# A change to a kernel

A Trainium2 kernel in raw Bass. Each change is traced through the code before it is run; then its result is given, and at the end why.

## The inputs

From the reference program:

~~~python
D_MODEL = 1024
BATCH = 1
SEQ = 512
DEPTH = 1
DEC_BATCH = 8
DEC_SEQ = 16
PAST_LEN = 512
CHUNK = 64
N_MEM = 256
EPS = 1e-6
GDN_HEADS = 4
GDN_DK = 128
GDN_DV = 128
GDN_CONV = 4
GDN_QK = GDN_HEADS * GDN_DK
GDN_V = GDN_HEADS * GDN_DV
GDN_CONV_DIM = 2 * GDN_QK + GDN_V
SC_DIM = 256
SC_GROUPS = 4
SC_CONV = 3
SB_HEADS = 4
SB_DH = 64
SB_W = SB_HEADS * SB_DH
SB_BLOCK = 128
D_MIX = GDN_V + SC_DIM + SB_W
IN_SIZES = (GDN_QK, GDN_QK, GDN_V, GDN_V, GDN_HEADS, GDN_HEADS,
            SC_DIM, SC_DIM, SC_DIM, SB_W, SB_W, SB_W)
D_IN = 2 * GDN_QK + 2 * GDN_V + 2 * GDN_HEADS + 3 * SC_DIM + 3 * SB_W
MEM_HEADS = 4
MEM_DH = 128
MEM_W = MEM_HEADS * MEM_DH
D_FF = 2816
FFN_CONV = 3
kernel_name = "hybrid_streaming_encoder_step"
F32 = jnp.float32
~~~

The reference program's inputs, by name, type and shape:

~~~text
x_prompt: float32 [1, 512, 1024]
x_sample: float32 [8, 16, 1024]
mem_prompt: float32 [1, 256, 1024]
state_gdn: float32 [1, 8, 4, 128, 128]
cache_gdn_conv: float32 [1, 8, 3, 1536]
cache_sc_conv: float32 [1, 8, 2, 256]
cache_sb_k: float32 [1, 8, 512, 4, 64]
cache_sb_v: float32 [1, 8, 512, 4, 64]
cache_mem_k: float32 [1, 8, 256, 4, 128]
cache_mem_v: float32 [1, 8, 256, 4, 128]
cache_ffn_conv: float32 [1, 8, 2, 2816]
norm_mix_g: float32 [1, 1024]
w_in: float32 [1, 1024, 3592]
gdn_conv_w: float32 [1, 4, 1536]
gdn_A_log: float32 [1, 4]
gdn_dt_bias: float32 [1, 4]
gdn_norm_g: float32 [1, 128]
sc_conv_w: float32 [1, 3, 256]
sc_norm_g: float32 [1, 256]
sb_norm_g: float32 [1, 256]
w_mix_out: float32 [1, 1024, 1024]
norm_mem_g: float32 [1, 1024]
mem_in_norm_g: float32 [1, 1024]
w_mq: float32 [1, 1024, 512]
w_mk: float32 [1, 1024, 512]
w_mv: float32 [1, 1024, 512]
mq_norm_g: float32 [1, 128]
mk_norm_g: float32 [1, 128]
w_mo: float32 [1, 512, 1024]
norm_ffn_g: float32 [1, 1024]
w_gate: float32 [1, 1024, 2816]
w_up: float32 [1, 1024, 2816]
ffn_conv_w: float32 [1, 3, 2816]
w_down: float32 [1, 2816, 1024]
~~~

## The kernel

This version passes the check below. Parts that the changes do not touch are left out, as marked.

~~~python
import concourse.bass as bass
from concourse import mybir
from contextlib import ExitStack
F32 = mybir.dt.float32
F32R = mybir.dt.float32r
ALU = mybir.AluOpType
ACT = mybir.ActivationFunctionType
AX = mybir.AxisListType
P = 128
D_MODEL, SEQ, DEC_BATCH, DEC_SEQ, PAST_LEN = 1024, 512, 8, 16, 512
KD = D_MODEL // P
TOK = SEQ + DEC_BATCH * DEC_SEQ
PT = SEQ // P
NT = TOK // P
HALF = TOK // 2
N_MEM, EPS = 256, 1e-6
HEADS, DK = 4, 128
GDN_DIM = 3 * HEADS * DK
SC_DIM, SB_W, SB_DH = 256, 256, 64
# ... lines 20 to 24 left out
CKCOL = SCOL + 3 * SC_DIM + SB_W
PAD = 3
NEG = -1.0e30
# ... lines 28 to 33 stand in the diff
              ("dtb", 4), ("alog", 4))
LANE_AT = {}
LANES = 0
# ... lines 37 to 41 left out
ARENA = 16512
R0 = ARENA
R1 = R0 + NT * D_MODEL * 4
# ... lines 45 to 47 left out
CQ = R3 + 16 * TOK * 4
KT = CQ + 2 * TOK * 4
YB = KT + 2 * TOK * 4
TILE = 2048
# ... lines 52 to 54 left out
def hybrid_step(nc, A, O):
    ctx = ExitStack()
    with ctx:
        at_r5 = [R5]
        def at(name, shape, offset, dt=F32):
            return nc.alloc_sbuf_tensor_at(name, shape, dt, offset=offset)
        def keep(name, shape, dt=F32):
            n = 4
            for s in shape[1:]:
                n *= s
            t = at(name, shape, at_r5[0], dt)
            at_r5[0] += (n + 31) // 32 * 32
            return t
        def sem(name):
            return ctx.enter_context(nc.semaphore(name))
        def spread(ap, axis, shape):
            return ap.unsqueeze(axis).to_broadcast(shape)
        xres = at("xres", [P, NT, D_MODEL], R0)
        mhi = at("mhi", [P, KD, N_MEM], R0, F32R)
        mlo = at("mlo", [P, KD, N_MEM], R0 + KD * N_MEM * 4, F32R)
        scr = [at(f"scr{n}", [P, HEADS, P], R0 + 2048 * n) for n in range(10)]
        att_a = [at(f"att_a{n}", [P, 640], R0 + 5152 * n) for n in range(DEEP)]
        att_m = [at(f"att_m{n}", [P, 648], R0 + 5152 * n + 2560) for n in range(DEEP)]
# ... lines 78 to 81 left out
        SLOT = (EARLY, EARLY + 4096, EARLY + 8192, R0 + 5152 * DEEP, RF, RF + 4096,
                R3 + 12 * TOK * 4, R3 + 12 * TOK * 4 + 4096)
        kTs = [at(f"kTs{n}", [P, 2, 512], SLOT[(0, 1, 4, 5)[n % 4]]) for n in range(DEC_BATCH)]
        vraw = [at(f"vraw{n}", [P, 4, 256], SLOT[(2, 3, 6, 7)[n % 4]]) for n in range(DEC_BATCH)]
        qbl = at("qbl", [P, 2, DEC_BATCH, 32], EARLY + 12288)
        ovs = [at(f"ovs{n}", [P, P], EARLY + 14336 + 512 * n) for n in range(2)]
# ... lines 88 to 94 stand in the diff
        kmT = [at(f"kmT{n}", [P, HEADS, N_MEM], EARLY + 4096 * n if n < 3 else R5 + 3328 + 4096 * (n - 3) if n < 5
                  else R1 + 4096 * (n - 5)) for n in range(DEC_BATCH)]
        vmask = [at(f"vmask{n}", [P, DEC_BATCH, P], R5 + 4096 * n) for n in range(2)]
        apart_q, apart_w = [at("apart_q", [P, 2, HEADS, P], R1), at("apart_w", [P, 2, HEADS, P], R1 + 2 * TILE)]
        smp_vn, smp_o = [at(f"smp{n}", [P, HEADS, P], R1 + TILE * (4 + n)) for n in range(2)]
        rsrc = [[at(f"rsrc{n}{m}", [P, HEADS, P], CQ + TILE * (2 * n + m)) for m in range(2)] for n in range(2)]
        sqG = [at(f"sqG{n}", [P, TOK], CQ + TOK * 4 * n) for n in range(2)]
        rG = [at(f"rG{n}", [P, TOK], KT + TOK * 4 * n) for n in range(2)]
# ... lines 103 to 113 left out
        cq = at("cq", [P, 2, TOK], CQ)
        yb = at("yb", [P, 2, TOK], YB)
        kT = at("kT", [P, 2, TOK], KT)
# ... lines 117 to 130 left out
        qz = [at(f"qz{n}", [P, HEADS, P], R3 + 51200 + TILE * n) for n in range(2)]
        oms = at("oms", [P, HEADS, P], R3 + 51200)
        pz = [at(f"pz{n}", [P, HEADS, 2, P], RF + 2 * TILE * n) for n in range(2)]
        act = at("act", [P, FT, TOK], R3)
        first_hi, first_lo = [at(f"first_{n}", [P, FIRST, TOK], EARLY + FIRST * TOK * 4 * i, F32R) for i, n in enumerate(("hi", "lo"))]
        ckv = keep("ckv", [P, NT, 512])
        yc = keep("yc", [P, 2, TOK])
        scC = at("scC", [P, 2, TOK], at_r5[0] - 2 * TOK * 4)
        mkout = at("mkout", [P, 2, 512], at_r5[0] - 2 * TOK * 4)
        memkT = keep("memkT", [P, HEADS, N_MEM])
        memv = keep("memv", [P, 2, 512])
        at_cb = at_r5[0]
        cb = [keep(f"cb{n}", [P, 672]) for n in range(2)]
        smp_v, smp_kb, smp_kd = [at(f"smp_{n}", [P, HEADS, P], o) for n, o in
                                 (("v", at_cb), ("kb", at_cb + 2688), ("kd", RF + 3 * TILE))]
        xn3 = [at(f"xn3{n}", [P, D_MODEL], at_r5[0] - 2 * 2688 - 4096 * (2 - n)) for n in range(2)]
        junk3 = at("junk3", [P, D_MODEL], at_r5[0] - 2 * 2688)
        ident = keep("ident", [P, P])
        ones = keep("ones", [P, P])
        uptri = keep("uptri", [P, P])
        up16 = keep("up16", [P, P])
# ... lines 152 to 157 stand in the diff
        own8 = keep("own8", [P, DEC_BATCH])
        w8hi = keep("w8hi", [P, KD, 8], F32R)
        w8lo = keep("w8lo", [P, KD, 8], F32R)
        lanes = keep("lanes", [P, LANES])
        epsc = keep("epsc", [P, 1])
        nA = keep("nA", [P, HEADS])
# ... lines 164 to 170 left out
        stat = keep("stat", [P, 3, 40])
        mstat = keep("mstat", [P, 4, NT, HEADS])
        gba = keep("gba", [P, NT, 8])
        beta = keep("beta", [P, NT, HEADS])
        gdec = keep("gdec", [P, NT, HEADS])
        gtmp = keep("gtmp", [P, 4, NT, HEADS])
        gcs = keep("gcs", [P, NT, 3, HEADS])
        kdec = keep("kdec", [P, NT, HEADS])
        bege = keep("bege", [P, NT, HEADS])
        etot = keep("etot", [P, NT, HEADS])
        etotS = keep("etotS", [P, HEADS, DEC_BATCH])
        cst = keep("cst", [P, 12, 27])
        scst = keep("scst", [P, 2, 18])
# ... lines 184 to 188 left out
        bank = [ctx.enter_context(nc.psum_tensor(f"bank{b}", [P, 512], F32)) for b in range(8)]
        bank_full = [sem(f"bank_full{b}") for b in range(8)]
        bank_free = [sem(f"bank_free{b}") for b in range(8)]
        w_loaded = [sem(f"w_loaded{n}") for n in range(3)]
        s = {n: sem(n) for n in (
# ... lines 194 to 200 stand in the diff
            *[f"mv_loaded{n}" for n in range(DEC_BATCH)], "om_hi", "qz_ready", "ffn_conv", "ffn_silu", "ahi_ready",
            "alo_ready", "out_sb", "out_mk", "out_mv", "out_rows", "out_frows", "out_pstate", "out_sstate",
            "out_y", "dve_chain", "act_chain", "pool_chain")}
        def flat(t):
            return t[:, :, :].rearrange("p a b -> p (a b)")
        def quad(b):
            return bank[b][:, :].rearrange("p (a b) -> p a b", a=4)
        def conv_s(t):
            return t[:, PAD + SEQ:PAD + SEQ + DEC_BATCH * (PAD + DEC_SEQ)].rearrange("p (b t) -> p b t", b=DEC_BATCH)
        def apart(t, n):
            return t.rearrange("p a (b c t) -> p a b c t", b=DEC_BATCH // 2, c=2)[:, :, :, n, :]
# ... lines 212 to 217 stand in the diff
            return qkvz[:, f, :] if f < 4 else yb[:, f - 4, :] if f < 6 else yc[:, f - 6, :]
        def dest1(n, mem, x):
# ... lines 220 to 229 left out
        def filled(eng, key):
            b, n = use[key]
            eng.wait_ge(bank_full[b], n)
            return b
        def evacuated(eng, key):
            b, n = use[key]
            eng.wait_ge(bank_free[b], n)
# ... lines 237 to 279 left out
        TILES_AT = [list(range(NT)) if l < SAMPLE_LEVELS else list(range(PT)) for l in range(LEVELS)]
        GN = (4, 5, 6, 7, 0, 1, 2, 3)
# ... lines 282 to 284 left out
        FIRST_EVENT = 3
        EVENT_AT = {FIRST_EVENT + e * (len(UNITS) - 1 - FIRST_EVENT) // (EVENTS - 1): e for e in range(EVENTS)}
# ... lines 287 to 293 stand in the diff
            T = nc.tensor
            def take(key, long=False, at=None):
                at = "long" if long else at or ring[0]
                b = rings[at][ring_at[at] % len(rings[at])]
                ring_at[at] += 1
                turns[b] += 1
                use[key] = (b, turns[b])
                if turns[b] > 1:
                    pe.wait_ge(bank_free[b], turns[b] - 1)
                return b
            def done(ins, key):
                ins.then_inc(bank_full[use[key][0]], 1)
# ... lines 306 to 326 left out
            def across_half(name, i, h):
                lo_cut(pe, i)
                wh, wl = wv(whi, i), wv(wlo, i)
                hs = slice(h * HALF, (h + 1) * HALF)
                for c in range(2):
                    b = take((name, c, h))
                    for k in range(KD):
                        cs = slice(c * P, (c + 1) * P)
# ... lines 335 to 341 left out
            def unit(name, i, c, h, at="bulk"):
# ... lines 343 to 345 left out
                hs, cs = slice(h * HALF, (h + 1) * HALF), slice(c * P, (c + 1) * P)
# ... lines 347 to 355 left out
            def fill():
                unit(*next(fills), at="few")
            def down(name, half, blks, left, tiles, ready=None, behind=lambda i: None):
# ... lines 359 to 362 left out
                for i in blks:
                    lo_cut(pe, i)
                    wh, wl = wv(whi, i), wv(wlo, i)
                    for kk in range(blocks[i][1]):
                        if ready:
                            ready(half, k)
                        hi, lo = left(half, k)
# ... lines 370 to 447 left out
            def values(n):
# ... lines 449 to 467 left out
                for b2 in range(2):
                    pe.wait_ge(s[f"vc_loaded{2 * x + b2}"], 16)
# ... lines 470 to 524 left out
            for t in range(NT):
                ins = T.transpose(bank[b][:, 8 * t:8 * t + 8], gT[0:8, t * P:(t + 1) * P], ident[0:8, 0:8])
            done(ins, ("gates", 2))
            def turn_keys():
                for t in range(NT):
                    evacuated(pe, ("ck", 0, t))
                for hp in range(2):
                    for g, ts in enumerate(((0, 1, 2, 3), (4,))):
                        b = take(("kT", hp, g))
                        for j, t in enumerate(ts):
                            ins = T.transpose(bank[b][:, j * P:(j + 1) * P], ckv[:, t, hp * P:(hp + 1) * P], ident[:, :])
# ... lines 536 to 538 left out
            for u, (name, i, c, h) in enumerate(UNITS):
# ... lines 540 to 542 left out
                if u not in EVENT_AT:
                    continue
# ... lines 545 to 564 left out
            fill()
            fill()
            for c in range(8):
                squares(c)
                if c in (3, 7):
                    fill()
            pe.wait_ge(s["gates"], 1)
            def decay_rows(i):
# ... lines 573 to 578 left out
                done(T.matmul(bank[b][:, :], ones[:, :], flat(rsrc[i % 2][0]), start=True, stop=True), ("grow", i))
            decay_rows(0)
            pe.wait_ge(s["l2_done"], 8)
            for i in range(NT):
                tt = slice(i * P, (i + 1) * P)
# ... lines 584 to 593 left out
                                   start=True, stop=True)
                done(ins, ("qk", i))
                pe.wait_ge(s["rhs_ready"], 2 * i + 2)
# ... lines 597 to 612 stand in the diff
                    b = take((name, i))
# ... lines 614 to 645 stand in the diff
                b = take(("wT", i))
                kb = smp_kb if i == PT else scr[2 + i % 2]
                for h in range(HEADS):
                    ins = T.matmul(bank[b][:, h * P:(h + 1) * P], kb[:, h, :], XT[i][:, h, :], start=True, stop=True)
# ... lines 650 to 656 left out
            def by_sample(b, h, left):
                for b2 in range(2):
                    for p in range(DEC_BATCH // 2):
                        r = slice(32 * p, 32 * p + 32)
                        ins = T.matmul(bank[b][r, h * P:(h + 1) * P], left[:, b2, h, r], stS[:, 2 * p + b2, h, :],
                                       start=False, stop=(b2 == 1))
                return ins
            def sample_new():
# ... lines 665 to 668 left out
                for h in range(HEADS):
                    T.matmul(bank[b][:, h * P:(h + 1) * P], XT[PT][:, h, :], smp_v[:, h, :], start=True, stop=False)
# ... lines 671 to 680 left out
            def turn_sample_out():
                evacuated(pe, ("o", PT))
                b = take(("oT", 0))
                for h in range(HEADS):
                    ins = T.transpose(bank[b][:, h * P:(h + 1) * P], smp_o[:, h, :], ident[:, :])
# ... lines 686 to 696 left out
            turn_vk(1)
            for i in range(PT):
                tt = slice(i * P, (i + 1) * P)
# ... lines 700 to 704 left out
                for h in range(HEADS):
                    o = bank[b][:, h * P:(h + 1) * P]
                    ins = T.matmul(o, XT[i][:, h, :], scr[i % 2][:, h, :], start=True, stop=(i == 0))
                    if i > 0:
                        ins = T.matmul(o, scr[6 + i % 2][:, h, :], stP[(i - 1) % 2][:, h, :], start=False, stop=True)
# ... lines 710 to 714 left out
                vn = scr[8 + i % 2]
                b = take(("dS", i))
                for h in range(HEADS):
                    ins = T.matmul(bank[b][:, h * P:(h + 1) * P], scr[4 + i % 2][:, h, :], vn[:, h, :],
# ... lines 719 to 879 left out
        def _(sp):
# ... lines 881 to 908 left out
            def load_v(bt):
                D(vraw[bt][:, :, :], A["cache_sb_v"][bt].rearrange("(j p) c -> p j c", p=P)).then_inc(s[f"vc_loaded{bt}"], 16)
# ... lines 911 to 987 left out
            for half in range(2):
                for t in range(NT):
                    evacuated(sp, ("dn", half, t))
                    c = slice(512 * half, 512 * half + 512)
# ... lines 992 to 997 left out
        def _(pool):
            G = nc.gpsimd
            chain = [0]
            def link(ins):
                chain[0] += 1
# ... lines 1003 to 1008 stand in the diff
                channel_multiplier=1).then_inc(s["ident_ready"], 1)
            def cut_lo(i):
                pool.wait_ge(s["w_hi_ready"], i + 1)
                G.tensor_tensor(wv(wlo, i), wv(wraw, i), wv(whi, i).bitcast(F32), ALU.subtract)\
# ... lines 1013 to 1016 left out
            G.tensor_tensor(w8lo[:, :, :], w8raw[:, :, :], w8hi[:, :, :].bitcast(F32), ALU.subtract)\
# ... lines 1018 to 1020 left out
            for t, v in ((ones, 1.0), (negm, NEG), (newm, 0.0), (own8, 1.0), (same16, 1.0)):
                G.memset(t[:, :], v)
            link(G.memset(same64[:, :], 1.0))
            sel(out=uptri[:, :], in_=ones[:, :], compare_op=ALU.is_ge, fill=0.0, base=0, pattern=[[1, P]],
                channel_multiplier=-1)
            sel(out=negm[:, :], in_=negm[:, :], compare_op=ALU.is_ge, fill=0.0, base=0, pattern=[[1, P]],
                channel_multiplier=-1)
            sel(out=own8[:, :], in_=own8[:, :], compare_op=ALU.is_ge, fill=0.0, base=0, pattern=[[-DEC_SEQ, DEC_BATCH]],
# ... lines 1029 to 1031 left out
            link(sel(out=s16, in_=s16, compare_op=ALU.is_ge, fill=0.0, base=0, pattern=grid, channel_multiplier=1))
            link(sel(out=s16, in_=s16, compare_op=ALU.is_ge, fill=0.0, base=DEC_SEQ - 1,
                     pattern=[[DEC_SEQ, DEC_BATCH], [0, DEC_SEQ]], channel_multiplier=-1))
            s64 = same64[:, :].rearrange("p (a b) -> p a b", a=2)
            link(sel(out=s64, in_=s64, compare_op=ALU.is_ge, fill=0.0, base=0, pattern=[[-64, 2], [0, 64]],
                     channel_multiplier=1))
            link(sel(out=s64, in_=s64, compare_op=ALU.is_ge, fill=0.0, base=63, pattern=[[64, 2], [0, 64]],
                     channel_multiplier=-1))
            sel(out=own8[:, :], in_=own8[:, :], compare_op=ALU.is_ge, fill=0.0, base=DEC_SEQ - 1,
                pattern=[[DEC_SEQ, DEC_BATCH]], channel_multiplier=-1)
            G.tensor_copy(lmask[:, 0, :], ident[:, :])
            for l in range(1, LEVELS):
                m = 1 << l
                v = lmask[:, l, :].rearrange("p (a b) -> p a b", b=m)
                u = uptri[:, :].rearrange("p (a b) -> p a b", b=m)
                ins = sel(out=v, in_=u, compare_op=ALU.is_ge, fill=0.0, base=0, pattern=[[-m, P // m], [0, m]],
                          channel_multiplier=1)
            link(ins)
            link(G.tensor_copy(up16[:, :], lmask[:, 4, :]))
# ... lines 1051 to 1056 stand in the diff
            link(G.tensor_copy(newm[0:64, 96:112], newi[0:64, 0:16]))
            link(G.tensor_copy(newm[64:P, 112:128], newi[64:P, 0:16]))
            G.tensor_scalar(newi[:, :], newm[:, :], -1.0, 1.0, ALU.mult, ALU.add).then_inc(s["consts"], 1)
            def decays(i):
                pool.wait_ge(s["dt_ready"], i + 1)
                if i >= 2:
                    pool.wait_ge(s["lt_ready"], i - 1)
                G.tensor_tensor(scr[8 + i % 2][:, :, :], scr[4 + i % 2][:, :, :],
                                spread(tri(i)[:, :], 1, [P, HEADS, P]), ALU.mult).then_inc(s["dtu_ready"], 1)
            decays(0)
# ... lines 1067 to 1081 stand in the diff
            for h in range(HEADS):
                if h >= 2:
                    filled(pool, ("dSs", h - 2, 1))
                G.tensor_tensor(vmask[h % 2][:, :, :], spread(smp_vn[:, h, :], 1, [P, DEC_BATCH, P]),
                                spread(own8[:, :], 2, [P, DEC_BATCH, P]), ALU.mult).then_inc(s["vm_ready"], 1)
            for n, f in enumerate(GN):
# ... lines 1088 to 1090 left out
                G.tensor_tensor(mxlo[:, f, :], mixed(f), mxhi[:, f, :].bitcast(F32), ALU.subtract)\
# ... lines 1092 to 1095 left out
        def _(act_e):
# ... lines 1097 to 1099 left out
            def link(ins):
                chain[0] += 1
                ins.then_inc(s["act_chain"], 1)
                e.wait_ge(s["act_chain"], chain[0])
            def cut_hi(i):
# ... lines 1105 to 1107 left out
                V(wv(whi, i), wv(wraw, i), ACT.Copy).then_inc(s["w_hi_ready"], 1)
            def rstd(col, n=1, width=D_MODEL):
                link(V(stat[:, 1, col:col + n], stat[:, 0, col:col + n], ACT.Ln, bias=epsc[:, :], scale=1.0 / width))
                V(stat[:, 2, col:col + n], stat[:, 1, col:col + n], ACT.Exp, scale=-0.5).then_inc(s["rstd_ready"], 1)
            def hi_part(kind, n, dst):
                for g in range(2):
                    b = filled(e, (kind, n, g))
                    V(dst[:, 4 * g:4 * g + 4], quad(b), ACT.Copy).then_inc(s["h_hi_ready"], 1)
# ... lines 1116 to 1118 left out
            def square1(n):
                e.wait_ge(s[f"x_loaded{n % XIN}"], 16 * (n // XIN + 1))
                link(V(junk[:, :], xin[n % XIN][:, :], ACT.Square, accum_out=stat[:, 0, n:n + 1]))
# ... lines 1122 to 1135 left out
            for t in range(2):
# ... lines 1137 to 1140 left out
                link(ins)
# ... lines 1142 to 1148 left out
            V(w8hi[:, :, :], w8raw[:, :, :], ACT.Copy).then_inc(s["w8_ready"], 1)
            cut_hi(4)
            for t in range(2):
                b = filled(e, ("mv", 0, t))
                V(memv[:, t, :], bank[b][:, :], ACT.Copy).then_inc(bank_free[b], 1)
# ... lines 1154 to 1156 left out
            for t in range(2):
                b = filled(e, ("memkT", t))
                V(memkT[:, :, t * P:(t + 1) * P], quad(b), ACT.Copy).then_inc(bank_free[b], 1)
# ... lines 1160 to 1162 left out
            def conv_half(ct, key, h):
                t = cb[ct % 2]
                b = filled(e, key)
                if h == 0:
                    V(t[:, PAD:PAD + HALF], bank[b][:, 0:HALF], ACT.Copy).then_inc(bank_free[b], 1)
                    return
                V(t[:, PAD + HALF:PAD + SEQ], bank[b][:, 0:SEQ - HALF], ACT.Copy)
                V(conv_s(t)[:, :, PAD:], bank[b][:, SEQ - HALF:HALF].rearrange("p (b t) -> p b t", b=DEC_BATCH),
                  ACT.Copy).then_inc(bank_free[b], 1)
# ... lines 1172 to 1174 left out
            def l2(c):
# ... lines 1176 to 1182 left out
                V(rA[c % 2][:, :], rA[c % 2][:, :], ACT.Exp, scale=-0.5).then_inc(s["rinv_ready"], 1)
            scale = SB_DH ** -0.5
            def sb_in(n):
# ... lines 1186 to 1193 left out
                for g, (c0, c1) in enumerate(((640 - w, 640),) if kind == "p" else ((0, 512), (512, 640))):
# ... lines 1195 to 1197 left out
                    V(att_m[n % DEEP][:, c0:c1], z, ACT.Sigmoid, scale=-scale).then_inc(bank_free[b], 1)
            def sb_turned(n):
                nb = SB_ITEMS[n][2] + 1 if SB_ITEMS[n][0] == "p" else 5
                for g in range(at_banks(n)):
                    b = filled(e, ("AT", n, g))
                    w = min(4, nb - 4 * g) * P
                    V(att_t[n % DEEP][:, 512 * g:512 * g + w], bank[b][:, 0:w], ACT.Copy).then_inc(bank_free[b], 1)
            def to_sbuf_half(dst, key, h):
                b = filled(e, key)
                V(dst[:, h * HALF:(h + 1) * HALF], bank[b][:, 0:HALF], ACT.Copy).then_inc(bank_free[b], 1)
# ... lines 1208 to 1214 left out
            for t in range(NT):
                b = filled(e, ("ck", 0, t))
                V(ckv[:, t, :], bank[b][:, :], ACT.Copy).then_inc(bank_free[b], 1)
            def keys_out():
                for hp in range(2):
                    for g, (c0, w) in enumerate(((0, SEQ), (SEQ, P))):
                        b = filled(e, ("kT", hp, g))
                        V(kT[:, hp, c0:c0 + w], bank[b][:, 0:w], ACT.Copy).then_inc(bank_free[b], 1)
            def to_yc(hp):
                b = filled(e, ("oc", hp))
                V(yc[:, hp, 0:SEQ], bank[b][:, :], ACT.Copy).then_inc(bank_free[b], 1)
            def samples_to_yc():
                b = filled(e, ("oc", 2))
                for h2 in range(2):
                    r = slice(64 * h2, 64 * h2 + 64)
                    for hp in range(2):
                        src = bank[b][r, :].rearrange("p (b a q t) -> p b a q t", b=DEC_BATCH, a=2, q=2)[:, :, hp, h2, :]
                        ins = V(yc[r, hp, SEQ:TOK].rearrange("p (b t) -> p b t", b=DEC_BATCH), src, ACT.Copy)
                ins.then_inc(bank_free[b], 1)
            def values_out(n):
# ... lines 1235 to 1238 left out
                V(ovs[x % 2][:, :], bank[b][:, 0:P], ACT.Copy).then_inc(bank_free[b], 1)
# ... lines 1240 to 1278 left out
            for c in range(8):
# ... lines 1280 to 1282 left out
                if c == 1:
                    evacuated(e, ("gates", 2))
                    e.wait_ge(s["gates_act"], 1)
                    V(gtmp[:, 0], gba[:, :, 0:4], ACT.Exp, scale=-1.0)
                    link(V(gtmp[:, 1], gtmp[:, 3], ACT.Abs))
                    link(V(gtmp[:, 1], gtmp[:, 1], ACT.Exp, scale=-1.0))
# ... lines 1289 to 1291 left out
            def row_sources(i):
                if i >= 2:
                    filled(e, ("brow", i - 2))
                for h in range(HEADS):
                    ins = V(rsrc[i % 2][0][:, h, :], tri(i)[:, :], ACT.Copy, scale=gdec[:, i, h:h + 1])
                ins.then_inc(s["rhs_ready"], 1)
# ... lines 1298 to 1303 stand in the diff
            row_sources(1)
            for i in range(NT):
# ... lines 1306 to 1309 left out
                V(scr[4 + i % 2][:, :, :], scr[4 + i % 2][:, :, :], ACT.Exp).then_inc(s["dt_ready"], 1)
                if i >= 2:
                    e.wait_ge(s["lt_ready"], i - 1)
                b = filled(e, ("grow", i))
                V(scr[6 + i % 2][:, :, :], quad(b), ACT.Exp).then_inc(bank_free[b], 1)
                if i + 2 < NT:
# ... lines 1316 to 1339 stand in the diff
                    ins = V(scr[6 + i % 2][:, :, :], quad(b), ACT.Copy, scale=-1.0)
                else:
                    e.wait_ge(s["apart_ready"], 1)
                    for n in range(2):
                        ins = V(apart(apart_w[:, n, :, :], n), apart(quad(b), n), ACT.Copy, scale=-1.0)
                ins.then_inc(bank_free[b], 1)
            def vn_part(i):
                b = filled(e, ("vn", i))
                V((smp_vn if i == PT else scr[8 + i % 2])[:, :, :], quad(b), ACT.Copy).then_inc(bank_free[b], 1)
            def o_part(i):
                b = filled(e, ("o", i) if i < PT else ("oT", 0))
                V(qkvz[:, 0:HEADS, i * P:(i + 1) * P], quad(b), ACT.Copy).then_inc(bank_free[b], 1)
            def group_rms(n):
                if n >= 2:
                    e.wait_ge(s["y_ready"], n - 1)
                for h in range(2):
                    b = filled(e, ("gn", n, h))
                    V(rG[n % 2][:, h * HALF:(h + 1) * HALF], bank[b][:, 0:HALF], ACT.Ln, bias=epsc[:, :],
                      scale=1.0 / (DK if GN[n] < 4 else SB_DH)).then_inc(bank_free[b], 1)
                evacuated(e, ("gn", n, 1))
                V(rG[n % 2][:, :], rG[n % 2][:, :], ACT.Exp, scale=-0.5).then_inc(s["rf_ready"], 1)
            def y_hi(n):
                e.wait_ge(s["y_ready"], n + 1)
                V(mxhi[:, GN[n], :], mixed(GN[n]), ACT.Copy).then_inc(s["yhi_ready"], 1)
            w_part(PT)
            w_part(0)
            for i in range(PT):
# ... lines 1367 to 1373 left out
                elif i == 1:
                    b = filled(e, ("o", PT))
                    V(smp_o[:, :, :], quad(b), ACT.Copy).then_inc(bank_free[b], 1)
# ... lines 1377 to 1385 left out
            def square_rows(n, base, name, junk):
                for half in range(2):
                    evacuated(e, (name, half, n))
                link(V(junk[:, :], xres[:, n, :], ACT.Square, accum_out=stat[:, 0, base + n:base + n + 1]))
# ... lines 1390 to 1410 left out
            for h in range(HEADS):
                if h >= 2:
                    e.wait_ge(s["qm_ready"], h - 1)
                for g in range(2):
                    b = filled(e, ("mqn", h, g))
                    V(rM[h % 2][:, g * HALF:(g + 1) * HALF], bank[b][:, 0:HALF], ACT.Ln, bias=epsc[:, :], scale=1.0 / DK)\
                        .then_inc(bank_free[b], 1)
                evacuated(e, ("mqn", h, 1))
                V(rM[h % 2][:, :], rM[h % 2][:, :], ACT.Exp, scale=-0.5).then_inc(s["qr_ready"], 1)
# ... lines 1420 to 1439 left out
            def om_part(i):
                b = filled(e, ("om", i))
                V(omhi[:, :, i * P:(i + 1) * P], quad(b), ACT.Copy).then_inc(s["om_hi"], 1)
# ... lines 1443 to 1461 left out
            V(oms[:, :, :], quad(b), ACT.Copy).then_inc(bank_free[b], 1)
# ... lines 1463 to 1472 left out
            def act_hi(n):
# ... lines 1474 to 1480 left out
                V(act_slots(n)[0], act[:, k, :], ACT.Copy).then_inc(s["ahi_ready"], 1)
# ... lines 1482 to 1513 left out
        def _(dve):
            V = nc.vector
            chain = [0]
            def link(ins):
                chain[0] += 1
                ins.then_inc(s["dve_chain"], 1)
                dve.wait_ge(s["dve_chain"], chain[0])
# ... lines 1521 to 1585 left out
            V.tensor_copy(flat(gba), bank[b][:, 0:8 * NT]).then_inc(bank_free[b], 1)
# ... lines 1587 to 1666 left out
            def beta_decay():
# ... lines 1668 to 1675 left out
                V.scalar_tensor_tensor(out=gdec[:, :, :], in0=gtmp[:, 2], scalar=-1.0,
                                       in1=spread(nA[:, :], 1, [P, NT, HEADS]), op0=ALU.mult, op1=ALU.mult)\
# ... lines 1678 to 1705 left out
            def decay_part(i):
# ... lines 1707 to 1709 left out
                V.tensor_tensor(gcs[:, i, 2, :], gcs[:, i, 1, :], gcs[:, i, 0, :], ALU.subtract).then_inc(s["dif_ready"], 1)
# ... lines 1711 to 1713 left out
                for h in range(HEADS):
                    ins = V.tensor_scalar(scr[4 + i % 2][:, h, :], bank[b][:, h * P:(h + 1) * P], gcs[:, i, 0, h:h + 1], 0.0,
                                          ALU.subtract, ALU.min)
                ins.then_inc(s["dif_ready"], 1)
            decay_part(0)
            for i in range(NT):
                tt = slice(i * P, (i + 1) * P)
# ... lines 1721 to 1725 left out
                d = scr[8 + i % 2][:, :, :]
                b = filled(dve, ("qk", i))
                V.tensor_tensor(qkD[i][:, :, :], quad(b), d, ALU.mult).then_inc(bank_free[b], 1)
                b = filled(dve, ("kk", i))
                V.tensor_tensor(LT[i][:, :, :], quad(b), d, ALU.mult).then_inc(bank_free[b], 1)
                evacuated(dve, ("kk", i))
                b = filled(dve, ("brow", i))
                V.tensor_tensor(LT[i][:, :, :], LT[i][:, :, :], quad(b), ALU.mult).then_inc(bank_free[b], 1)
                evacuated(dve, ("grow", i))
                er = scr[6 + i % 2]
# ... lines 1736 to 1739 left out
                V.tensor_tensor(qkvz[:, 0:HEADS, tt], qkvz[:, 0:HEADS, tt], er[:, :, :], ALU.mult).then_inc(s["lt_ready"], 1)
# ... lines 1741 to 1744 left out
            def vk_part(i):
                b = filled(dve, ("Vt", i))
                slots = (smp_v, smp_kb, smp_kd) if i == PT else (scr[i % 2], scr[2 + i % 2], scr[4 + i % 2])
                if 2 <= i < PT:
                    filled(dve, ("dS", i - 2))
                V.tensor_tensor(slots[0][:, :, :], quad(b), spread(beta[:, i, :], 2, [P, HEADS, P]), ALU.mult)\
                    .then_inc(bank_free[b], 1)
                b = filled(dve, ("Kt", i))
                V.tensor_tensor(slots[1][:, :, :], quad(b), spread(bege[:, i, :], 2, [P, HEADS, P]), ALU.mult)\
# ... lines 1754 to 1774 stand in the diff
                V.tensor_tensor(sqG[n % 2][:, :], mixed(GN[n]), mixed(GN[n]), ALU.mult).then_inc(s["sqf_ready"], 1)
            def y_part(n):
# ... lines 1777 to 1780 left out
                if f < 4:
                    link(ins)
# ... lines 1783 to 1797 left out
            vk_part(1)
            for i in range(PT):
                b = filled(dve, ("dS", i))
                if i == 0:
                    V.tensor_copy(stP[0][:, :, :], quad(b)).then_inc(bank_free[b], 1)
# ... lines 1803 to 1808 left out
                if i + 2 < PT:
                    vk_part(i + 2)
# ... lines 1811 to 1826 left out
            def add_res(name, half, t):
                b = filled(dve, (name, half, t))
                c = slice(512 * half, 512 * half + 512)
# ... lines 1830 to 1837 left out
            def norm_lo(kind, n):
                c = slice(n * P, (n + 1) * P)
# ... lines 1840 to 1883 left out
            def om_part(i):
# ... lines 1885 to 1887 left out
                V.tensor_tensor(omlo[:, :, c], quad(b), omhi[:, :, c].bitcast(F32), ALU.subtract).then_inc(bank_free[b], 1)
# ... lines 1889 to 1923 left out
            def act_lo(n):
# ... lines 1925 to 1927 left out
                V.tensor_tensor(lo, act[:, k, :], hi.bitcast(F32), ALU.subtract).then_inc(s["alo_ready"], 1)
# ... lines 1929 to 2013 left out
~~~

## The check

Each version is built for the chip and then run in the instruction-level simulator with its race detector on. The run must end, and the outputs must be finite and agree with the reference within bounds. A version can fail by a data race, a semaphore race, a deadlock, NaN or inf, wrong values, a read of memory that it has not written, or a refusal by the build. The simulator fills memory that was never written with NaN and refuses most reads of bytes that still belong to an earlier tile. The race detector takes semaphore waits and drains, with what follows from them, as order. Queue order serves between TensorE's matmuls and transposes, except in the row-tile case below; on another engine it does not order a compute instruction's write after an earlier compute instruction's read, whatever the distance. It also counts as data races, when nothing orders them, two engines on one PSUM bank and 32-partition quadrant, reads included; two matmuls from different row tiles of one tiling mode into one bank and quadrant; and two Pool instructions in which different Q7 cores both read or both write the same 16 partitions, the cores being counted from each operand's start partition. A wait on an engine's compute instruction covers its earlier compute instructions. Most reads of SBUF or PSUM bytes last written under another tensor's name are refused, padding included.

## Change 1, to the kernel above

~~~diff
--- before.py
+++ after.py
@@ -28,6 +28,8 @@
 RING = 6
 BLK = 2048
 LEVELS = 7
+BLOCK = 64
+LM_RING = 10
 XIN = 4
 SAMPLE_LEVELS = 4
 LANE_SIZES = (("w8", 64), ("cacheT", 288), ("cacheS", 32), ("gmk", 128), ("gcw", 48), ("scw", 6), ("gout", 8), ("gmq", 1),
@@ -88,7 +90,11 @@
         XT = [at(f"XT{n}", [P, HEADS, P], EARLY + TILE * n) for n in range(NT)]
         qkD = [at(f"qkD{n}", [P, HEADS, P], EARLY + TILE * (NT + n) if n < 2 else RF + TILE * (n - 2)) for n in range(NT)]
         LT = [at(f"LT{n}", [P, HEADS, P], R5 + TILE * n) for n in range(NT)]
-        XY = [at(f"XY{n}", [P, HEADS, P], CQ + TILE * n) for n in range(NT)]
+        BT = TILE // 2
+        LTb = [at(f"LTb{n}", [P, HEADS, BLOCK], KT + BT * n) for n in range(NT)]
+        XTb = [at(f"XTb{n}", [P, HEADS, BLOCK], R0 + TILE * (1, 1, 3, 3, 5)[n] + BT * (n % 2)) for n in range(NT)]
+        Xb = [at(f"Xb{n}", [P, HEADS, BLOCK], R0 + TILE * (7, 7, 9, 9, 5)[n] + BT * (n % 2 if n < PT else 1)) for n in range(NT)]
+        lmb = [at(f"lmb{n}", [P, HEADS, BLOCK], CQ + BT * n) for n in range(LM_RING)]
         stS = at("stS", [P, DEC_BATCH, HEADS, P], R1 + 20480)
         stP = [at(f"stP{n}", [P, HEADS, P], R1 + 20480 + 16384 + 2048 * n) for n in range(2)]
         mkraw = [at(f"mkraw{n}", [P, 2, 512], R1 + 12288 + 4096 * n if n < 7 else EARLY) for n in range(DEC_BATCH)]
@@ -152,6 +158,7 @@
         same16 = keep("same16", [P, P])
         same64 = keep("same64", [P, P])
         lmask = keep("lmask", [P, LEVELS, P])
+        bident = keep("bident", [P, BLOCK])
         negm = keep("negm", [P, P])
         newm = keep("newm", [P, 224])
         newi = keep("newi", [P, 224])
@@ -194,7 +201,7 @@
             "eps_ready", "ident_ready", "consts", "small_loaded", "gmin_loaded", "gmix_loaded", *[f"x_loaded{n}" for n in range(XIN)], "rstd_ready", "xn_ready", "h_hi_ready",
             "w_hi_ready", "w_lo_ready", "w_lo_dve", "w8_ready", "kstep", "conv_done", "sig_ready", "silu_done", "sq_ready", "rinv_ready",
             "l2_done", "gates", "gates_act", "rhs_ready", "dif_ready", "dt_ready", "dtu_ready", "small_exp",
-            "lt_ready", "xt0_ready", "lm_ready", "kd_ready", *[f"vc_loaded{n}" for n in range(DEC_BATCH)],
+            "lt_ready", "xt0_ready", "xb_ready", "xt_zero", "lb_ready", "lm_ready", "kd_ready", *[f"vc_loaded{n}" for n in range(DEC_BATCH)],
             *[f"kc_loaded{n}" for n in range(DEC_BATCH)], "yb_ready", "apart_ready", "A_ready", "q_blocks", "st_loaded", "vm_ready", "sqf_ready", "rf_ready", "y_ready",
             "yhi_ready", "ylo_ready", "xres_loaded", "gm_loaded", "f_loaded", "qsq_ready", "qr_ready", "qm_ready",
             "max_ready", "prob_ready", *[f"mc_loaded{n}" for n in range(DEC_BATCH)],
@@ -212,6 +219,12 @@
         def act_slots(n):
             j = n % (FIRST + KD)
             return (first_hi[:, j, :], first_lo[:, j, :]) if j < FIRST else (hhi[:, j - FIRST, :], hlo[:, j - FIRST, :])
+        def last_level(i):
+            return LEVELS - 2 if i < PT else SAMPLE_LEVELS - 1
+        def half64(g):
+            return slice(BLOCK * g, BLOCK * g + BLOCK)
+        def packed(b):
+            return bank[b][:, 0:HEADS * BLOCK].rearrange("p (a b) -> p a b", a=HEADS)
         def tri(i):
             return uptri if i < PT else up16
         def mixed(f):
@@ -287,7 +300,7 @@
         assert len(EVENT_AT) == EVENTS
         FILL = [(("z", n), b, c, h) for n, b in enumerate(B_Z) for c in range(2) for h in range(2)] \
             + [("sB", B_SB, c, h) for c in range(2) for h in range(2)]
-        LM_ORDER = [(l, i) for l in range(1, LEVELS) for i in TILES_AT[l]]
+        LM_ORDER = [(l, i) for l in range(1, LEVELS - 1) for i in TILES_AT[l]]
         block = ctx.enter_context(nc.Block())
         @block.tensor
         def _(pe):
@@ -597,16 +610,13 @@
                 b = take(("brow", i))
                 done(T.matmul(bank[b][:, :], ones[:, :], flat(rsrc[i % 2][1]), start=True, stop=True), ("brow", i))
                 fill()
-            def turn_x(l, i):
-                b = take(("X", l, i))
-                for h in range(HEADS):
-                    ins = T.transpose(bank[b][:, h * P:(h + 1) * P], XT[i][:, h, :], ident[:, :])
-                done(ins, ("X", l, i))
-            for i in range(NT):
-                pe.wait_ge(s["xt0_ready"], i + 1)
-                turn_x(0, i)
-                if i == 2:
-                    fill()
+            fill()
+            def by_block(b, left, right):
+                for h in range(HEADS):
+                    for g in range(2):
+                        ins = T.matmul(packed(b)[half64(g), h, :], left[half64(g), h, :], right[half64(g), h, :],
+                                       start=True, stop=True)
+                return ins
             def turn_vk(i):
                 tt = slice(i * P, (i + 1) * P)
                 for name, f0 in (("Vt", 8), ("Kt", 4)):
@@ -614,32 +624,40 @@
                     for h in range(HEADS):
                         ins = T.transpose(bank[b][:, h * P:(h + 1) * P], qkvz[:, f0 + h, tt], ident[:, :])
                     done(ins, (name, i))
-            for l in range(1, LEVELS):
-                if l == LEVELS - 1:
-                    turn_vk(PT)
+            for l in range(1, LEVELS - 1):
                 for i in TILES_AT[l]:
-                    pe.wait_ge(s["lm_ready"], LM_ORDER.index((l, i)) + 1)
-                    evacuated(pe, ("X", l - 1, i))
+                    n = LM_ORDER.index((l, i))
+                    pe.wait_ge(s["lm_ready"], n + 1)
+                    pe.wait_ge(s["xb_ready"], n + 1)
                     b = take(("Y", l, i))
-                    for h in range(HEADS):
-                        ins = T.matmul(bank[b][:, h * P:(h + 1) * P], scr[4 + LM_ORDER.index((l, i)) % 2][:, h, :],
-                                       XY[i][:, h, :], start=True, stop=True)
-                    done(ins, ("Y", l, i))
-                if l == LEVELS - 1:
-                    turn_vk(0)
+                    done(by_block(b, lmb[n % LM_RING], Xb[i]), ("Y", l, i))
                 if l < 3:
                     fill()
                 for i in TILES_AT[l]:
                     evacuated(pe, ("Y", l, i))
                     b = take(("dX", l, i))
-                    for h in range(HEADS):
-                        ins = T.matmul(bank[b][:, h * P:(h + 1) * P], XY[i][:, h, :], XT[i][:, h, :],
-                                       start=True, stop=True)
-                    done(ins, ("dX", l, i))
-                if l < LEVELS - 1:
-                    for i in TILES_AT[l + 1]:
-                        evacuated(pe, ("dX", l, i))
-                        turn_x(l, i)
+                    done(by_block(b, Xb[i], XTb[i]), ("dX", l, i))
+            upper, lower = half64(0), half64(1)
+            for i in range(PT):
+                evacuated(pe, ("dX", LEVELS - 2, i))
+                b = take(("X", LEVELS - 2, i))
+                for h in range(HEADS):
+                    ins = T.transpose(packed(b)[upper, h, :], XT[i][upper, h, upper], ident[upper, upper])
+                done(ins, ("X", LEVELS - 2, i))
+            turn_vk(PT)
+            for i in range(PT):
+                evacuated(pe, ("X", LEVELS - 2, i))
+                b = take(("Y", LEVELS - 1, i))
+                for h in range(HEADS):
+                    ins = T.matmul(packed(b)[lower, h, :], LT[i][upper, h, lower], Xb[i][upper, h, :], start=True, stop=True)
+                done(ins, ("Y", LEVELS - 1, i))
+            turn_vk(0)
+            for i in range(PT):
+                evacuated(pe, ("Y", LEVELS - 1, i))
+                b = take(("dX", LEVELS - 1, i))
+                for h in range(HEADS):
+                    ins = T.matmul(packed(b)[upper, h, :], Xb[i][lower, h, :], XT[i][lower, h, lower], start=True, stop=True)
+                done(ins, ("dX", LEVELS - 1, i))
             def w_part(i):
                 evacuated(pe, ("dX", (LEVELS if i < PT else SAMPLE_LEVELS) - 1, i))
                 pe.wait_ge(s["kd_ready"], 1 if i == PT else i + 2)
@@ -1003,6 +1021,7 @@
                 ins.then_inc(s["pool_chain"], 1)
                 pool.wait_ge(s["pool_chain"], chain[0])
             sel = G.affine_select
+            upper, lower = half64(0), half64(1)
             G.memset(epsc[:, :], EPS).then_inc(s["eps_ready"], 1)
             link(G.memset(ident[:, :], 0.0))
             sel(out=ident[:, :], in_=ident[:, :], compare_op=ALU.not_equal, fill=1.0, base=0, pattern=[[-1, P]],
@@ -1051,6 +1070,9 @@
             for l in range(LEVELS):
                 up = lmask[:, l + 1, :] if l < LEVELS - 1 else uptri[:, :]
                 link(G.tensor_tensor(lmask[:, l, :], up, lmask[:, l, :], ALU.subtract))
+            link(G.tensor_copy(lmask[lower, 0:LEVELS - 1, upper], lmask[lower, 0:LEVELS - 1, lower]))
+            link(G.tensor_copy(bident[upper, :], ident[upper, upper]))
+            link(G.tensor_copy(bident[lower, :], ident[lower, lower]))
             link(G.tensor_tensor(newi[:, 0:P], same16[:, :], up16[:, :], ALU.subtract))
             for q in range(1, 8):
                 link(G.tensor_tensor(newi[:, 0:16], newi[:, 0:16], newi[:, 16 * q:16 * q + 16], ALU.add))
@@ -1067,15 +1089,19 @@
             for i in range(NT):
                 if i + 1 < NT:
                     decays(i + 1)
-                evacuated(pool, ("brow", i))
-                link(G.tensor_tensor(XT[i][:, :, :], LT[i][:, :, :], spread(lmask[:, 0, :], 1, [P, HEADS, P]), ALU.mult))
-                G.tensor_tensor(XT[i][:, :, :], spread(ident[:, :], 1, [P, HEADS, P]), XT[i][:, :, :], ALU.subtract)\
+                pool.wait_ge(s["lb_ready"], i + 1)
+                link(G.tensor_tensor(XTb[i][:, :, :], LTb[i][:, :, :], spread(lmask[:, 0, upper], 1, [P, HEADS, BLOCK]), ALU.mult))
+                G.tensor_tensor(XTb[i][:, :, :], spread(bident[:, :], 1, [P, HEADS, BLOCK]), XTb[i][:, :, :], ALU.subtract)\
                     .then_inc(s["xt0_ready"], 1)
             for n, (l, i) in enumerate(LM_ORDER):
-                if n >= 2:
-                    filled(pool, ("Y",) + LM_ORDER[n - 2])
-                G.tensor_tensor(scr[4 + n % 2][:, :, :], LT[i][:, :, :], spread(lmask[:, l, :], 1, [P, HEADS, P]),
+                if n >= LM_RING:
+                    filled(pool, ("Y",) + LM_ORDER[n - LM_RING])
+                G.tensor_tensor(lmb[n % LM_RING][:, :, :], LTb[i][:, :, :], spread(lmask[:, l, upper], 1, [P, HEADS, BLOCK]),
                                 ALU.mult).then_inc(s["lm_ready"], 1)
+                if n == LM_RING - 1:
+                    for j in range(NT):
+                        ins = G.memset(XT[j][:, :, :], 0.0)
+                    ins.then_inc(s["xt_zero"], 1)
             for i in B_OUT[0]:
                 cut_lo(i)
             evacuated(pool, ("vn", PT))
@@ -1298,6 +1324,11 @@
                 for h in range(HEADS):
                     ins = V(rsrc[i % 2][1][:, h, :], ident[:, :], ACT.Copy, scale=beta[:, i, h:h + 1])
                 ins.then_inc(s["rhs_ready"], 1)
+            def blocks_out(i):
+                e.wait_ge(s["lt_ready"], i + 1)
+                for g in range(2):
+                    ins = V(LTb[i][half64(g), :, :], LT[i][half64(g), :, half64(g)], ACT.Copy)
+                ins.then_inc(s["lb_ready"], 1)
             e.wait_ge(s["gates"], 1)
             filled(e, ("z", NI - 1, 0))
             row_sources(0)
@@ -1316,24 +1347,26 @@
                     row_sources(i + 2)
                 if i < 4:
                     z_out(4 + i)
-            def to_x(l, i):
-                b = filled(e, ("X", l, i))
-                V(XY[i][:, :, :], quad(b), ACT.Copy).then_inc(bank_free[b], 1)
-            for i in range(NT):
-                to_x(0, i)
-            for l in range(1, LEVELS):
+                if i >= 1:
+                    blocks_out(i - 1)
+            blocks_out(PT)
+            for l in range(1, LEVELS - 1):
                 for i in TILES_AT[l]:
                     b = filled(e, ("Y", l, i))
-                    V(XY[i][:, :, :], quad(b), ACT.Copy).then_inc(bank_free[b], 1)
-                if l < LEVELS - 1:
-                    for i in TILES_AT[l + 1]:
-                        to_x(l, i)
+                    V(Xb[i][:, :, :], packed(b), ACT.Copy).then_inc(bank_free[b], 1)
                 if l == 3:
                     for j in range(4):
                         V(qkvz[:, 12 + j, :], qkvz[:, 12 + j, :], ACT.Silu)
                     e.preload_act_table_set(LN_EXP)
                 if l in (4, 5):
                     cut_hi(B_OUT[0][l - 4])
+            upper, lower = half64(0), half64(1)
+            for i in range(PT):
+                b = filled(e, ("X", LEVELS - 2, i))
+                V(Xb[i][upper, :, :], packed(b)[upper, :, :], ACT.Copy).then_inc(bank_free[b], 1)
+            for i in range(PT):
+                b = filled(e, ("Y", LEVELS - 1, i))
+                V(Xb[i][lower, :, :], packed(b)[lower, :, :], ACT.Copy, scale=-1.0).then_inc(bank_free[b], 1)
             def w_part(i):
                 b = filled(e, ("wT", i))
                 if i < PT:
@@ -1754,21 +1787,37 @@
                     .then_inc(s["kd_ready"], 1)
                 V.tensor_tensor(slots[2][:, :, :], quad(b), spread(kdec[:, i, :], 2, [P, HEADS, P]), ALU.mult)\
                     .then_inc(bank_free[b], 1)
-            for l in range(1, LEVELS):
+            def turn_blocks(i):
+                V.transpose(flat(Xb[i]), flat(XTb[i])).then_inc(s["xb_ready"], 1)
+            for i in range(NT):
+                dve.wait_ge(s["xt0_ready"], i + 1)
+                turn_blocks(i)
+            for l in range(1, LEVELS - 1):
                 if l == 3:
                     V.memset(apart_w[:, :, :, :], 0.0)
                     link(V.memset(apart_q[:, :, :, :], 0.0))
                     for n in range(2):
                         ins = V.tensor_copy(apart(apart_q[:, n, :, :], n), apart(qkvz[:, 0:HEADS, SEQ:TOK], n))
                         ins.then_inc(s["apart_ready"], 1)
-                if l == LEVELS - 1:
-                    vk_part(PT)
-                    vk_part(0)
                 if l < 3:
                     gate_yb(1, l - 1)
                 for i in TILES_AT[l]:
                     b = filled(dve, ("dX", l, i))
-                    V.tensor_tensor(XT[i][:, :, :], XT[i][:, :, :], quad(b), ALU.subtract).then_inc(bank_free[b], 1)
+                    if l < last_level(i):
+                        V.tensor_tensor(XTb[i][:, :, :], XTb[i][:, :, :], packed(b), ALU.subtract).then_inc(bank_free[b], 1)
+                        evacuated(dve, ("dX", l, i))
+                        turn_blocks(i)
+                        continue
+                    dve.wait_ge(s["xt_zero"], 1)
+                    for g in range(2):
+                        ins = V.tensor_tensor(XT[i][half64(g), :, half64(g)], XTb[i][half64(g), :, :], packed(b)[half64(g), :, :],
+                                              ALU.subtract)
+                    ins.then_inc(bank_free[b], 1)
+            vk_part(PT)
+            vk_part(0)
+            for i in range(PT):
+                b = filled(dve, ("dX", LEVELS - 1, i))
+                V.tensor_copy(XT[i][half64(0), :, half64(1)], packed(b)[half64(0), :, :]).then_inc(bank_free[b], 1)
             def group_square(n):
                 if n >= 2:
                     filled(dve, ("gn", n - 2, 1))
~~~

### Trace

1. The hunks, in the diff's order.
 - Constants: `BLOCK = 64`, `LM_RING = 10`.
 - Buffers: `XY` goes. `LTb`, `XTb`, `Xb` and `lmb` come in, each [P, 4, 64] fp32, at fixed addresses.
 - `bident` is kept, 256 B a partition.
 - Semaphores `xb_ready`, `xt_zero`, `lb_ready` are added. Helpers `last_level`, `half64`, `packed` are added.
 - `LM_ORDER` drops level 6.
 - TensorE: the `X` transposes go. `by_block` runs 64x64 products in bank columns 0 to 255. Level 6 becomes three 64x64 passes.
 - Pool: masks are packed, `XTb` is built, a ring of 10 masked blocks is filled, `XT` is zeroed.
 - ScalarE: `blocks_out` copies diagonal blocks of `LT`, and `Xb` is evacuated.
 - VectorE: `turn_blocks`, updates of `XTb`, the last levels into `XT`.

2. Does the algebra of the split hold? A level computes XT -= XT·(LT·mask)·XT. Through level 5 this stays inside 64x64 diagonal blocks. At the end XT = [[A, B], [0, D]] with B = -A·LT_ud·D. The `Y` pass gives LT_ud^T·A^T, the copy has `scale=-1.0`, and the `dX` pass multiplies by `XT[i][lower, h, lower]`, giving B. The arithmetic is right.

3. Is `V.transpose(flat(Xb[i]), flat(XTb[i]))` enough, given that the Trainium skill's VectorE page allows only independently transposed 32x32 blocks? Its last use follows level 4, when diagonal blocks are 32 wide and the other 32x32 blocks are zero. The 64-wide transpose needed after level 5 goes through TensorE with `ident[upper, upper]`. This suspicion closes on `if l < last_level(i)`.

4. Do the half-array matmuls collide in PSUM? In `by_block`, g = 0 reads partitions 0-63 and writes 0-63; g = 1 reads and writes 64-127. The row tiles differ and so do the quadrants. Each level-6 pass has a single row tile. Every matmul has `start=True, stop=True` and nothing accumulates, so clearing bits harms nothing.

5. Masks: `lmask[lower, 0:LEVELS - 1, upper]` receives the lower diagonal, [64, 6, 64] on both sides, with `link` before and after. `bident` is written in two linked copies before `consts`. `XT` is zeroed after n = 9, and VectorE waits `xt_zero` before its first write of `XT`. These are in order.

6. Addresses. TOK = 512 + 128 = 640, so `2 * TOK * 4` = 5120. From `KT = CQ + 2 * TOK * 4`, KT = CQ + 5120, and YB = CQ + 10240. TILE = 2048, BT = 1024.
 - `LTb[n]` at KT + 1024n covers CQ + 5120 to CQ + 10240.
 - `lmb[n]` at CQ + 1024n, n = 0..9, covers CQ to CQ + 10240.
 - `rsrc[n][m]` at CQ + 2048(2n + m): `rsrc[1][0]` is CQ + 4096 to 6144, and `rsrc[1][1]` is CQ + 6144 to 8192.
 Hence `lmb[5..9]` are exactly `LTb[0..4]`. `LTb[0]` is the upper half of `rsrc[1][0]`, and `LTb[1]`, `LTb[2]` are `rsrc[1][1]`.

7. Is `rsrc[1]` dead when `LTb[0]` is written? ScalarE trip i = 1 runs `row_sources(i + 2)`, that is `row_sources(3)`, filling `rsrc[1]`. Then come `z_out(5)` and `blocks_out(0)`. The latter waits only `lt_ready` >= 1, from VectorE's trip 0, and writes `LTb[0]`, CQ + 5120 to 6144. TensorE has yet to read `flat(rsrc[1][0])` for ("grow", 3), whose source was only just produced. No printed wait puts that read before the copy. The bodies of `z_out` and part of `decay_rows` are left out.

8. The next trip shows the same with fewer hidden lines. At i = 2, `blocks_out(1)` waits `lt_ready` >= 2 and writes CQ + 6144 to 7168. TensorE's `T.matmul(..., flat(rsrc[i % 2][1]))` for ("brow", 3) reads those bytes in its trip 3, after `rhs_ready` >= 8, an increment made in ScalarE's trip 1. Nothing printed orders the two. If the copy lands first, the matmul also reads bytes carrying another tensor's name. The old `XY` shared this region too, but its first write waited for ("X", 0, i), issued after the whole decay loop. That wait is removed.

9. Pool, n = 0..4: each instruction reads `LTb[i]` and writes `lmb[0..4]`. At n = 5, (l, i) = (2, 0), it writes `lmb[5]`, the bytes of `LTb[0]`. The earlier read of `LTb[0]` was n = 0 on the same queue. Between them stands only `if n >= LM_RING: filled(...)`, which is false for n < 10. No `link` stands there either. Queue order on Pool does not order a write after an earlier read, so n = 0 against n = 5 is left unordered.

10. Could a wait in `XTb`'s build cover it? Those links come before n = 0, so they cover only the reads for `XTb`. At n = 10, (3, 0), Pool reads `LTb[0]` after `lmb[5]` overwrote it: bytes under another tensor's name, and level-2 data besides. That comes later than step 9.

11. Remaining places: `xb_ready` values. VectorE turns five tiles for level 1, then one per tile while `l < last_level(i)`. Tile 4 stops after level 3 and levels 4 and 5 hold four tiles, so turn number n + 1 matches `LM_ORDER[n]`. For `lmb` reuse, n = 10 waits the `Y` of n = 0, so the ring itself is guarded against its TensorE reader.

12. Weighing. The earliest conflict is ScalarE's `LTb` copies against TensorE's pending reads of `rsrc[1]`, with no printed order between them. A certain conflict follows on Pool at n = 10 over `LTb[0]`, which n = 5 overwrote. The refusal of a read under another name is the close rival, since the copy may land first at `brow` 3. The unordered accesses exist whichever side comes first, so a data race is the forecast.

Verdict before the run: it fails with a data race (chance of passing: 3 in 100).

### Result

The version failed with a data race.

~~~text
RaceCondition: Single-core race (core 0)
WRITE(LTb0_105) without proper synchronization with prior op WRITE(rsrc10_157) which is Activation instruction #286, but this WRITE is only synchronized with Activation instructions through #270.
Prior Instruction I-8276 : ACT Activation out=[dt.float32@rsrc10_157_set+256:[[512, 128], [1, 128]]] in=[dt.float32@uptri_231_set:[[128, 128], [1, 128]], 0, dt.float32@gdec_250_set+14:[[20, 128], [1, 1]], 0] func=ActivationFunctionType.Copy 
Current Instruction I-8285 : ACT Activation wait:S[lt_ready]>=1 out=[dt.float32@LTb0_105_set:[[256, 64], [1, 256]]] in=[dt.float32@LT0_100_set:[[512, 64], [128, 4], [1, 64]], 0, 1, 0] func=ActivationFunctionType.Copy 
~~~

## Trying a fix

Step 7 found this overlap: `blocks_out(0)` (I-8285) behind `lt_ready` >= 1 rewrites bytes of `rsrc10_157`; the message pairs it with Activation #286 (I-8276), covered only through #270. Steps 9 and 10 found `lmb[5]` on `LTb[0]`. Repair: copy after `rsrc[1]` retires, keep five ring slots.

~~~diff
--- before.py
+++ after.py
@@ -30,5 +30,5 @@
 LEVELS = 7
 BLOCK = 64
-LM_RING = 10
+LM_RING = 5
 XIN = 4
 SAMPLE_LEVELS = 4
@@ -1087,7 +1087,7 @@
                                 spread(tri(i)[:, :], 1, [P, HEADS, P]), ALU.mult).then_inc(s["dtu_ready"], 1)
             decays(0)
+            for i in range(1, NT):
+                decays(i)
             for i in range(NT):
-                if i + 1 < NT:
-                    decays(i + 1)
                 pool.wait_ge(s["lb_ready"], i + 1)
                 link(G.tensor_tensor(XTb[i][:, :, :], LTb[i][:, :, :], spread(lmask[:, 0, upper], 1, [P, HEADS, BLOCK]), ALU.mult))
@@ -1326,5 +1326,5 @@
                 ins.then_inc(s["rhs_ready"], 1)
             def blocks_out(i):
-                e.wait_ge(s["lt_ready"], i + 1)
+                e.wait_ge(s["lt_ready"], max(i + 1, PT))
                 for g in range(2):
                     ins = V(LTb[i][half64(g), :, :], LT[i][half64(g), :, half64(g)], ACT.Copy)
@@ -1348,7 +1348,6 @@
                 if i < 4:
                     z_out(4 + i)
-                if i >= 1:
-                    blocks_out(i - 1)
-            blocks_out(PT)
+            for i in range(NT):
+                blocks_out(i)
             for l in range(1, LEVELS - 1):
                 for i in TILES_AT[l]:
~~~

`lt_ready` >= 4 follows `brow` 3, the last read of `rsrc[1]`, so every `LTb` write is ordered. Five ring slots end at `KT`. With the copies after ScalarE's loop, Pool must issue all `decays` before its first `lb_ready` wait, or the engines deadlock; the split loop does that. The earlier `XT` memsets follow `lb_ready` 5. A hidden race among the packed `scr` buffers or left-out lines remains the main risk, smaller than the certain faults removed. Chance of passing: 77 in 100.

The patched version passed the check.

The run confirms that the patched order and layout satisfy the check (not run on a chip). The patch cures both faults: it orders the `LTb` writes after the use of `rsrc[1]`, and it separates `LTb` from `lmb`. It gives up five ring slots and the overlap of block copies with the decay loop; an `LTb` address clear of every live buffer, if one is free, would keep both. "So every `LTb` write is ordered" was argued for `rsrc[1]` alone. `LTb` also fills the bytes of `kT`, and the order after the use of `kT` rests on left-out lines and on the pass. "Pool must issue all `decays`" is too strong: on printed lines the first `lb_ready` wait needs them only through `decays(3)`. No hunk ran alone.

## Why change 1 failed

The rule is that a write over bytes used before must be ordered after their last writer and every reader since, the writing engine's own instructions included. Between compute instructions, apart from queue order between TensorE's matmuls and transposes, the race detector takes that order from semaphore waits and drains, with what follows from them. Queue order on ScalarE did not order these two writes for it.

Before the change, `XY` shared the region safely, because its first write waited for `("X", 0, i)`, issued after TensorE's decay loop.

A chip would be harmed (not run). By the Trainium skill's PSUM page ScalarE is strict FIFO, but the copy can also overwrite the rows before TensorE's `("grow", 3)` matmul reads them. Separately, the n = 10 product uses already masked level-2 data even in perfect queue order.

The trace in hindsight. Step 7 decided it, with the right bytes and the right missing order. The reported pair is ScalarE's own two writes, which no step named; step 12 is false in "The earliest conflict is ScalarE's `LTb` copies against TensorE's pending reads", since the write that fills `rsrc[1][0]` and the write of `LTb[0]` conflict before those reads. Step 7 rested partly on left-out `z_out` and `decay_rows` lines; the result settles that nothing there orders the writes. Steps 9 and 10, on `lmb[5]` against `LTb[0]`, were not reached by the failing run. The patched version has neither, since its ring of five ends at `KT`, where `LTb` begins.

To carry over. When a new buffer overlays a region and its first write moves earlier, list the region's latest writers and readers, the writing engine's own instructions included, and find the wait or drain that covers each, directly or through another engine. Also compare the new overlays with one another in bytes, as `lmb` and `LTb` here.
